# A change to a kernel

A Trainium2 kernel in Tile. Each change is traced through the code before it is run; then its result is given, and at the end why.

## The inputs

From the reference program:

~~~python
D_MODEL = 1024
BATCH = 1
SEQ = 2048
DEPTH = 1
DEC_BATCH = 1
DEC_SEQ = 64
PAST_LEN = 512
CHUNK = 64
D_A = D_MODEL
D_B = D_MODEL
D_MIX = D_A + D_B
CONV_A_W = 3
CONV_B_W = 4
SSM_HEADDIM = 64
SSM_HEADS = D_B // SSM_HEADDIM
SSM_GROUPS = 4
D_STATE = 128
D_XBC = D_B + 2 * SSM_GROUPS * D_STATE
SPLITS = [D_A, D_A, D_A, D_A, D_B, D_XBC, SSM_HEADS]
D_IN_PROJ = sum(SPLITS)
EPS = 1e-5
kernel_name = "hybrid_shortconv_ssd_stream_step"
_first_inputs = setup_inputs
_narrow_inputs = setup_inputs
~~~

The reference program's inputs, by name, type and shape:

~~~text
x_prompt: float32 [1, 2048, 1024]
x_sample: float32 [1, 64, 1024]
state_conv_a: float32 [1, 1, 2, 1024]
state_conv_b: float32 [1, 1, 3, 2048]
state_ssm: float32 [1, 1, 16, 64, 128]
c_prompt: float32 [1, 1024]
c_sample: float32 [1, 1024]
w_mod: float32 [1, 1024, 3072]
b_mod: float32 [1, 3072]
norm_in_w: float32 [1, 1024]
w_in: float32 [1, 1024, 7184]
conv_a_w: float32 [1, 3, 1024]
norm_a_w: float32 [1, 1024]
conv_b_w: float32 [1, 4, 2048]
conv_b_b: float32 [1, 2048]
dt_bias: float32 [1, 16]
a_log: float32 [1, 16]
d_skip: float32 [1, 16]
norm_b_w: float32 [1, 1024]
w_out: float32 [1, 2048, 1024]
norm_f_w: float32 [1024]
~~~

## The kernel

This version passes the check below. Parts that the changes do not touch are left out, as marked.

~~~python
from contextlib import ExitStack
import concourse.bass as bass
import concourse.tile as tile
from concourse import mybir
from concourse._compat import with_exitstack
F32 = mybir.dt.float32
F32R = mybir.dt.float32r
AF = mybir.ActivationFunctionType
ALU = mybir.AluOpType
D = 1024
NP_TOK = 2048
NS_TOK = 64
NTOK = NP_TOK + NS_TOK
KT = D // 128
NCH = 17
NH = 16
EPS = 1e-5
BLOCKS = [(0, 384, 0), (384, 384, 0), (768, 512, 0), (1280, 384, 0), (1664, 384, 64)]
# ... lines 19 to 27 left out
):
    nc = tc.nc
    PE, ACT, DVE, POOL, SP = nc.tensor, nc.scalar, nc.vector, nc.gpsimd, nc.sync
    x_prompt, x_sample = x_prompt[0], x_sample[0]
    w_mod, w_in, w_out = w_mod[0], w_in[0], w_out[0]
# ... lines 33 to 35 left out
    def pool(stack, name, bufs=1, **kw):
        return stack.enter_context(tc.tile_pool(name=name, bufs=bufs, **kw))
# ... lines 38 to 40 left out
    va_d = dram.tile([NCH, 128, 8, 128], F32, tag="va_d", name="va_d")
    r_d = dram.tile([NCH * NH, 128], F32, tag="r_d", name="r_d")
    g_d = dram.tile([2, D], F32, tag="g_d", name="g_d")
# ... lines 44 to 46 left out
    ident, umask = cst[:, 0:128], cst[:, 128:256]
# ... lines 48 to 53 left out
    cvec = const.tile([128, 2, KT], F32, tag="cvec", name="cvec")
# ... lines 55 to 59 left out
    mhalf = const.tile([128, 1], F32, tag="mhalf", name="mhalf")
    stats = pool(ctx, "stats", bufs=4)
# ... lines 62 to 71 left out
    def rsqrt_mean(ss, n, out):
        ms = stats.tile([128, 1], F32, tag="ms", name="ms")
        DVE.tensor_scalar(out=ms[:n], in0=ss, scalar1=1.0 / D, scalar2=EPS, op0=ALU.mult, op1=ALU.add)
        POOL.tensor_tensor(out=out, in0=ms[:n], in1=mhalf[:n], op=ALU.pow)
    wo = {}
    def phase_project():
# ... lines 78 to 80 left out
        hhi, hlo = [None] * KT, [None] * KT
        def open_h(name, ks):
            big = pool(hstack, name, side="right", reuse_waits="tile")
            for k in ks:
# ... lines 85 to 87 left out
        def bank(no=None):
            if no is None:
                no = ring.pop(0)
                ring.append(no)
            return psum.tile([128, 512], F32, tag=f"bank{no}", name=f"bank{no}")
        for no in range(8):
            bank(no)
        wp = pool(stack, "wp", bufs=1, reuse_waits="tile")
        wring = {"raw": [0, 1], "whi": [0, 1, 2, 3], "wlo": [0, 1, 2, 3]}
        def wtile(kind, shape, dtype, name):
            no = wring[kind].pop(0)
            wring[kind].append(no)
            return wp.tile(shape, dtype, tag=f"{kind}{no}", name=name)
        bp = pool(stack, "bp", bufs=2, reuse_waits="tile")
        def load_w(col, n=128):
            raw = wtile("raw", [128, KT, 128], F32, "raw")
            SP.dma_start(out=raw[:, :, 0:n], in_=w_in[:, col:col + n].rearrange("(k p) f -> p k f", p=128))
            return raw
        def split(raw, hi, lo):
            ACT.copy(out=hi, in_=raw)
            DVE.tensor_tensor(out=lo, in0=raw, in1=hi.bitcast(F32), op=ALU.subtract)
        def split_w(raw):
            hi = wtile("whi", [128, KT, 128], F32R, "whi")
            lo = wtile("wlo", [128, KT, 128], F32R, "wlo")
            split(raw, hi, lo)
            return hi, lo
        open_h("ha", range(4))
        start = ExitStack()
        xp = pool(start, "xp", bufs=7, reuse_waits="tile")
        mods = ExitStack()
# ... lines 118 to 124 stand in the diff
        def load_x(blk):
            b0, npr, nsm = blk
            parts = [(i * 128, 128, x_prompt[b0 + i * 128:b0 + (i + 1) * 128, :]) for i in range(npr // 128)]
            if nsm:
                parts.append((npr, nsm, x_sample))
            out = []
            for off, n, src in parts:
                t = xp.tile([128, D], F32, tag="xt", name="xt")
# ... lines 133 to 148 stand in the diff
                PE.transpose(pt[:, off:off + n], t[:n, k * 128:(k + 1) * 128], ident[:n, :n])
            return pt
        def make_h(blk, k, pt):
            b0, npr, nsm = blk
            h32 = bp.tile([128, 512], F32, tag="acc", name="h32")
            for s, o, n in ((0, 0, npr), (1, npr, nsm)):
                if n:
                    ACT.activation(out=hhi[k][:, b0 + o:b0 + o + n], in_=pt[:, o:o + n], func=AF.Identity,
                                   scale=scol[:, k, s:s + 1], bias=bcol[:, k, s:s + 1])
                    DVE.tensor_scalar(out=h32[:, o:o + n], in0=pt[:, o:o + n], scalar1=scol[:, k, s:s + 1],
                                      scalar2=bcol[:, k, s:s + 1], op0=ALU.mult, op1=ALU.add)
# ... lines 160 to 162 left out
        def load_piece(g, j):
            t = mp.tile([128, 2, 512], F32, tag="praw", name="praw", bufs=8)
            SP.dma_start(out=t, in_=w_mod.rearrange("(p k) n -> p k n", k=KT)[:, 2 * j:2 * j + 2, g * 512:(g + 1) * 512])
            return t
        def mod_native(pieces):
            ps = bank()
            for j, raw in enumerate(pieces):
                for i in range(2):
                    kk = 2 * j + i
                    PE.matmul(ps[0:2, :], cvec[:, :, kk], raw[:, i, :], start=(kk == 0), stop=(kk == KT - 1))
            return ps
        def mod_group(pieces):
            ps = bank()
            for j, raw in enumerate(pieces):
                hi = mp.tile([128, 2, 512], F32R, tag="phi", name="phi", bufs=3)
                lo = mp.tile([128, 2, 512], F32R, tag="plo", name="plo", bufs=3)
                split(raw, hi, lo)
                for i in range(2):
                    kk = 2 * j + i
                    PE.matmul(ps[0:4, :], cw[:, kk, 0:4], hi[:, i, :], start=(kk == 0), stop=False)
                    PE.matmul(ps[0:4, :], cw[:, kk, 2:6], lo[:, i, :], start=False, stop=(kk == KT - 1))
            return ps
        def mod_half(half, ps2, r):
            pm = bank()
            pm4 = pm[:, 0:8 * r].rearrange("p (a k s) -> p a k s", a=2, s=r)
            for a, ps in enumerate(ps2):
                mrow = mp.tile([4, 512], F32, tag="mrow", name="mrow")
                ACT.copy(out=mrow[0:r], in_=ps[0:r, :])
                for j in range(4):
                    PE.transpose(pm4[:, a, j, :], mrow[0:r, j * 128:(j + 1) * 128], ident[0:r, 0:r])
            m = stats.tile([128, 2, 4, 4], F32, tag="mcol", name="mcol", bufs=1)
            ks = slice(4 * half, 4 * half + 4)
            DVE.tensor_copy(out=m[:, :, :, 0:r], in_=pm4)
            if r == 4:
                DVE.tensor_tensor(out=m[:, :, :, 0:2], in0=m[:, :, :, 0:2], in1=m[:, :, :, 2:4], op=ALU.add)
            for a, col in ((0, bcol), (1, scol)):
                bm = ini[:, 64 + 8 * a + 4 * half:68 + 8 * a + 4 * half].unsqueeze(2).to_broadcast([128, 4, 2])
                DVE.tensor_tensor(out=col[:, ks, :], in0=m[:, a, :, 0:2], in1=bm, op=ALU.add)
            nin = par[:, 120 + 4 * half:124 + 4 * half].unsqueeze(2).to_broadcast([128, 4, 2])
            DVE.scalar_tensor_tensor(out=scol[:, ks, :], in0=scol[:, ks, :], scalar=1.0, in1=nin, op0=ALU.add, op1=ALU.mult)
        def project(w, blk, ps=None, ks=range(KT)):
# ... lines 204 to 206 left out
            hi, lo = w
# ... lines 208 to 217 left out
        def conv(row, wcol, taps, o, n):
            acc = bp.tile([128, 512], F32, tag="acc", name="acc")
# ... lines 220 to 224 left out
        def xbc_tile(t):
# ... lines 226 to 233 left out
            def evac(i, ps):
# ... lines 235 to 246 left out
                acc = conv(row, lambda k: cb_w(k, t), 4, b0, n)
# ... lines 248 to 298 left out
                out = bp.tile([128, 512], F32, tag="acc" if alt else "out", name="va_out", bufs=2 if alt else 3)
# ... lines 300 to 303 left out
                        DVE.tensor_copy(out=mix["va"][:, 7, 0:nsm], in_=out[:, npr:npr + nsm])
# ... lines 305 to 315 left out
        def dt_parts():
# ... lines 317 to 328 left out
            def split_dt():
                raw, w = held["raw"], held["w"]
# ... lines 331 to 343 left out
            def softplus():
# ... lines 345 to 347 left out
                pt = [bank(), bank()]
                for c in range(NCH):
                    n = 128 if c < 16 else 64
                    PE.transpose(pt[c // 12][:n, (c % 12) * 32:(c % 12) * 32 + 32], dtT[:, c * 128:c * 128 + n], ident[0:32, 0:32])
                DVE.memset(raw_t[:, 16, :], 0.0)
                for b, c0, c1, n in ((0, 0, 12, 128), (1, 12, 16, 128), (1, 16, 17, 64)):
                    v = pt[b][:, 0:384].rearrange("p (c w) -> p c w", w=32)[:n, c0 - 12 * b:c1 - 12 * b, :]
                    DVE.tensor_tensor(out=raw_t[:n, c0:c1, :], in0=v[:, :, 0:16],
                                      in1=bias[:n].unsqueeze(1).to_broadcast([n, c1 - c0, NH]), op=ALU.add)
                    DVE.tensor_tensor(out=raw_t[:n, c0:c1, :], in0=v[:, :, 16:32], in1=raw_t[:n, c0:c1, :], op=ALU.add)
# ... lines 358 to 360 left out
                DVE.tensor_scalar(out=q, in0=e, scalar1=2.0, scalar2=None, op0=ALU.add)
                DVE.reciprocal(out=q, in_=q)
                DVE.tensor_tensor(out=e, in0=e, in1=q, op=ALU.mult)
                DVE.tensor_tensor(out=q, in0=e, in1=e, op=ALU.mult)
                DVE.tensor_scalar(out=sr, in0=q, scalar1=2.0 / 15, scalar2=2.0 / 13, op0=ALU.mult, op1=ALU.add)
                for m in (11, 9, 7, 5, 3, 1):
                    DVE.tensor_tensor(out=sr, in0=sr, in1=q, op=ALU.mult)
                    DVE.tensor_scalar(out=sr, in0=sr, scalar1=2.0 / m, scalar2=None, op0=ALU.add)
                DVE.tensor_tensor(out=e, in0=e, in1=sr, op=ALU.mult)
                DVE.scalar_tensor_tensor(out=flat(dt_t), in0=flat(raw_t), scalar=0.0, in1=flat(e), op0=ALU.max, op1=ALU.add)
                DVE.tensor_scalar(out=av, in0=av, scalar1=-1.0, scalar2=None, op0=ALU.mult)
                DVE.tensor_tensor(out=raw_t, in0=dt_t, in1=av.unsqueeze(1).to_broadcast([128, NCH, NH]), op=ALU.mult)
                DVE.memset(raw_t[64:128, 16, :], 0.0)
                held["da"] = raw_t
            def decays():
                da = flat(held["da"])
                pc, pl = bank(), bank()
                PE.matmul(pc[:, 0:nn], umask, da, start=True, stop=True)
                PE.matmul(pl[:, 0:nn], ones, da, start=True, stop=True)
# ... lines 380 to 383 left out
            def turn():
                pt = bank()
                at = row_tile([128, 3, 128], "acum_t", True)
                for j, n in enumerate((128, 128, 16)):
                    PE.transpose(pt[:n, j * 128:(j + 1) * 128], flat(acum)[:, j * 128:j * 128 + n], ident)
                DVE.tensor_copy(out=at[:, 0:2, :], in_=pt[:, 0:256].rearrange("p (j t) -> p j t", t=128))
                DVE.tensor_copy(out=at[0:16, 2, :], in_=pt[0:16, 256:384])
                SP.dma_start(out=r_d[0:256, :].rearrange("(j p) t -> p j t", p=128), in_=at[:, 0:2, :])
                SP.dma_start(out=r_d[256:272, :], in_=at[0:16, 2, :])
            return load, split_dt, project_dt, softplus, decays, turn
        gate_held = {}
        def gate_load(i):
            g, j = i // 4, i % 4
# ... lines 397 to 418 stand in the diff
        def turn_state():
            it = gate_held["state"]
            ot = wtile("whi", [128, 8, 128], F32, "ssm_t")
            for hf in range(2):
                pt = bank()
                for j in range(4):
# ... lines 425 to 431 stand in the diff
        xs = load_x(BLOCKS[0])
        pieces = {0: [load_piece(0, j) for j in range(4)], 2: [load_piece(2, j) for j in range(4)]}
        o = 0
        for ap in (conv_a_w[0], norm_a_w, conv_b_w[0], conv_b_b, norm_b_w, norm_in_w):
            n = ap.shape[0] * ap.shape[1] // 128
            SP.dma_start(out=rows[o:o + n, :], in_=tile_rows(ap))
            o += n
        SP.dma_start(out=irow[0:16, :], in_=tile_rows(state_conv_a[0, 0]))
        SP.dma_start(out=irow[16:64, :], in_=tile_rows(state_conv_b[0, 0]))
        SP.dma_start(out=irow[64:80, :], in_=tile_rows(b_mod)[0:16, :])
        raws = {0: load_w(work[0][0])}
        pieces[1] = [load_piece(1, j) for j in range(4)]
        raws[1] = load_w(work[1][0])
        pieces[3] = [load_piece(3, j) for j in range(4)]
        POOL.memset(ones, 1.0)
        POOL.memset(mhalf, -0.5)
        POOL.memset(cw[:, :, 4:6].bitcast(F32), 0.0)
# ... lines 449 to 455 stand in the diff
        pt = bank()
        PE.transpose(pt[:, 0:128], rows, ident)
        PE.transpose(pt[:, 128:208], irow, ident[0:80, 0:80])
        DVE.tensor_copy(out=par, in_=pt[:, 0:128])
        DVE.tensor_copy(out=ini, in_=pt[:, 128:208])
        ws = {0: split_w(raws[0])}
# ... lines 462 to 499 stand in the diff
                if last and f == 1:
                    ws[NW] = split_w(raws.pop(NW))
        start.close()
        rpa = pool(stack, "rpa", bufs=1, reuse_waits="tile")
        rpb = pool(hstack, "rpb", bufs=2, side="right", reuse_waits="tile")
        def row_tile(shape, name, first):
# ... lines 506 to 541 stand in the diff
            order = (3, 2, 1, 0, 7, 6, 5, 4)
            for kn, k in enumerate(order):
                for (b0, npr, nsm), ps in zip(BLOCKS, pss):
                    n = npr + nsm
                    for q, (a, h) in enumerate(((hi, hhi), (hi, hlo), (lo, hhi))):
                        PE.matmul(ps[:, 0:n], a[:, k, :], h[k][:, b0:b0 + n],
                                  start=(kn == 0 and q == 0), stop=(kn == KT - 1 and q == 2))
            hstack.close()
            wop = pool(ctx, "wop", side="right", reuse_waits="tile")
            for k in reversed(range(16)):
                wo[k] = (wop.tile([128, D], F32R, tag=f"woh{k}", name=f"woh{k}"),
                         wop.tile([128, D], F32R, tag=f"wol{k}", name=f"wol{k}"))
            mix["sp1"] = pool(ctx, "sp1", side="right", reuse_waits="tile")
            raw_o = {}
            for kind in ("whi", "wlo"):
                wring[kind].pop()
            kinds = ["raw", "raw"] + ["whi", "wlo"] * 3
            def load_o(k):
                raw_o[k] = wtile(kinds[k % 8], [128, D], F32, "wo_raw")
                SP.dma_start(out=raw_o[k], in_=w_out[k * 128:(k + 1) * 128, :])
            prefetch(FIRST, 0)
            for k in range(8):
                load_o(k)
            decay(FIRST, 0)
# ... lines 566 to 577 stand in the diff
    mix = {}
    loads, held, vb_of = {}, {}, {}
    CHUNKS = [16] + list(range(16))
    FIRST = CHUNKS[0]
    def split_wo(k, raw):
        hi, lo = wo[k]
        nw = na_w(k) if k < 8 else nb_w(k - 8)
        ACT.activation(out=hi, in_=raw, func=AF.Copy, scale=nw)
        DVE.scalar_tensor_tensor(out=lo, in0=raw, scalar=nw, in1=hi.bitcast(F32), op0=ALU.mult, op1=ALU.subtract)
    def ntok(c):
        return 128 if c < 16 else 64
    def prefetch(c, hf):
        p = mix["sp1"]
        if c < 16:
            xb = p.tile([128, 8, 128], F32, tag="xb", name="xb", bufs=2)
            SP.dma_start(out=xb, in_=xb_d[c, :, hf])
            rb = p.tile([128, 8, 128], F32, tag="rb", name="rb")
            SP.dma_start(out=rb, in_=r_d[c * 16 + hf * 8:c * 16 + hf * 8 + 8, :].partition_broadcast(128))
            loads[c, hf] = [xb, rb]
            return
        xb = p.tile([128, 16, NS_TOK], F32, tag="xb", name="xb", bufs=2)
        rb = p.tile([128, 16, NS_TOK], F32, tag="rb", name="rb")
        lt = p.tile([128, 16, NS_TOK], F32, tag="lt", name="lt", bufs=2)
        SP.dma_start(out=rb, in_=r_d[256:272, 0:NS_TOK].partition_broadcast(128))
        SP.dma_start(out=xb, in_=xb_d[c, :, :, :, 0:NS_TOK].rearrange("p h s t -> p (h s) t"))
        for h in range(2):
            q = slice(8 * h, 8 * h + 8)
            loads[c, h] = [xb[:, q, :], rb[:, q, :]]
            held[c, h] = lt[:, q, :]
    def prefetch_z(c, hf):
        n = ntok(c)
        zt = mix["sp"].tile([128, 4, 128], F32, tag="zt", name="zt", bufs=2)
        SP.dma_start(out=zt[:, :, 0:n], in_=z_d[c, :, hf * 4:hf * 4 + 4, 0:n])
        loads[c, hf].append(zt)
    def decay(c, hf):
        n, h0 = ntok(c), hf * 8
        rb = loads[c, hf][1]
        if c == 16:
            lt = held[c, hf]
        else:
            lt = mix["sp1"].tile([128, 8, 128], F32, tag="lt", name="lt", bufs=2)
        for h in range(8):
            ACT.activation(out=lt[:n, h, 0:n], in_=rb[:n, h, 0:n], func=AF.Relu, scale=-1.0,
                           bias=acum[:n, c, h0 + h:h0 + h + 1])
        ACT.activation(out=lt[:n, :, 0:n], in_=lt[:n, :, 0:n], func=AF.Exp, scale=-1.0)
        held[c, hf] = lt
    def phase_mix():
        stack = ExitStack()
        psum = pool(stack, "ps2", bufs=5, space=bass.MemoryType.PSUM, reuse_waits="tile")
        sp = mix["sp"] = pool(stack, "sp", bufs=1, reuse_waits="tile")
        def bank(tag):
            return psum.tile([128, 512], F32, tag=tag, name=tag, bufs=5 if tag == "sd" else 3)
        def prefetch_va(c):
            va = sp.tile([128, 8, 128], F32, tag="va", name="va")
            SP.dma_start(out=va[:, :, 0:ntok(c)], in_=va_d[c, :, :, 0:ntok(c)])
            return va
        def prefetch_x(c):
            xr = sp.tile([128, D], F32, tag="xr", name="xr", bufs=2)
            SP.dma_start(out=xr[:ntok(c)], in_=x_prompt[c * 128:c * 128 + 128, :] if c < 16 else x_sample)
            return xr
# ... lines 638 to 646 left out
        def ssd1(c, hf):
# ... lines 648 to 673 left out
        def ssd2(c, hf):
            n = ntok(c)
            xb = loads[c, hf][0]
            lt, et, bc, xd, xe = held[c, hf]
            py, ps = bank("sd"), bank("sd")
            py4 = py.rearrange("p (s t) -> p s t", t=128)
            po4 = None
            for j in range(4):
                for e in range(2):
                    PE.matmul(py4[64 * e:64 * e + 64, j, 0:n], xd[:n, 2 * j + e, :], lt[:n, 2 * j + e, 0:n],
                              start=True, stop=True)
            if c:
                po4 = bank("sd").rearrange("p (s t) -> p s t", t=128)
                for j in range(4):
                    PE.matmul(po4[:, j, 0:n], state[:, hf, j * 128:(j + 1) * 128], xb[:, 6 + j // 2, 0:n],
                              start=True, stop=True)
            for g in range(2):
                PE.matmul(ps[:, g * 256:(g + 1) * 256], bc[:n, g, :],
                          xe[:n, 4 * g:4 * g + 4, :].rearrange("p h q -> p (h q)"), start=True, stop=True)
            held[c, hf] = et, py4, po4, ps
        def join1(c, hf):
            n = ntok(c)
            xb = loads[c, hf][0]
            et, py4, po4, ps = held[c, hf]
            yt = sp.tile([128, 4, 128], F32, tag="yt", name="yt", bufs=2)
            for j in range(4):
                DVE.scalar_tensor_tensor(out=yt[:, j, 0:n], in0=xb[:, j, 0:n], scalar=dcol[:, 4 * hf + j:4 * hf + j + 1],
                                         in1=py4[:, j, 0:n], op0=ALU.mult, op1=ALU.add)
            if c:
                DVE.tensor_tensor(out=et[:, :, 0:n], in0=po4[:, :, 0:n], in1=et[:, :, 0:n], op=ALU.mult)
                DVE.tensor_tensor(out=yt[:, :, 0:n], in0=yt[:, :, 0:n], in1=et[:, :, 0:n], op=ALU.add)
            held[c, hf] = yt, ps
        def join2(c, hf):
            n, h0 = ntok(c), hf * 8
            yt, ps = held.pop((c, hf))
            zt = loads.pop((c, hf))[2]
            if hf == 0:
                vb_of[c] = sp.tile([128, 8, 128], F32, tag="vb", name="vb")
            st = state[:, hf, :]
            if c:
                DVE.tensor_tensor(out=st.rearrange("p (h q) -> p h q", q=64), in0=st.rearrange("p (h q) -> p h q", q=64),
                                  in1=cdec[:, c, h0:h0 + 8].unsqueeze(2).to_broadcast([128, 8, 64]), op=ALU.mult)
                DVE.tensor_tensor(out=st, in0=ps, in1=st, op=ALU.add)
            else:
                DVE.tensor_copy(out=st, in_=ps)
            DVE.tensor_tensor(out=vb_of[c][:, 4 * hf:4 * hf + 4, 0:n], in0=yt[:, :, 0:n], in1=zt[:, :, 0:n], op=ALU.mult)
        def store_state(dst):
            for hf in range(2):
                ot = sp.tile([128, 4, 128], F32, tag="yt", name="ssm_out", bufs=2)
                pt = bank("sd")
                for j in range(4):
                    PE.transpose(pt[:, j * 128:(j + 1) * 128], state[:, hf, j * 128:(j + 1) * 128], ident)
                ACT.copy(out=ot, in_=pt.rearrange("p (j t) -> p j t", t=128))
                SP.dma_start(out=dst[0, 0].rearrange("(t e) q n -> (e q) t n", e=2)[:, 4 * hf:4 * hf + 4, :], in_=ot)
        def split_act(v, n, tag):
            hl = sp.tile([128, 2, 8, 128], F32R, tag=tag, name=tag)
            ACT.copy(out=hl[:, 0, :, 0:n], in_=v[:, :, 0:n])
            return hl
        def split_dve(v, n, hl, tag):
            DVE.tensor_tensor(out=hl[:, 1, :, 0:n], in0=v[:, :, 0:n], in1=hl[:, 0, :, 0:n].bitcast(F32), op=ALU.subtract)
            ACT.activation(out=v[:, :, 0:n], in_=v[:, :, 0:n], func=AF.Square)
            sq = stats.tile([128, 128], F32, tag="sq" + tag, name="sq" + tag, bufs=1)
            DVE.tensor_reduce(out=sq[:, 0:n], in_=v[:, :, 0:n].rearrange("p s t -> p t s"),
                              axis=mybir.AxisListType.X, op=ALU.add)
            return sq
        def inv_rms(sq, n, tag):
            pr = bank("sd")
            PE.matmul(pr[:n, 0:1], sq[:, 0:n], ones[:, 0:1], start=True, stop=True)
            r = stats.tile([128, 1], F32, tag=tag, name=tag, bufs=2)
            rsqrt_mean(pr[:n, 0:1], n, r[:n])
            return r
        def out_mm(hl, k0, c, nn):
            n = ntok(c)
            ps = bank("mm")
            for k in range(8):
                hi, lo = wo[k0 + k]
                for i, (a, w) in enumerate(((0, hi), (0, lo), (1, hi))):
                    PE.matmul(ps[:n], hl[:, a, k, 0:n], w[:, nn * 512:(nn + 1) * 512],
                              start=(k == 0 and i == 0), stop=(k == 7 and i == 2))
            return ps
        def take_a(c, ps, r):
            n = ntok(c)
            t = sp.tile([128, 512], F32, tag="t", name="t", bufs=2)
            ACT.activation(out=t[:n], in_=ps[:n], func=AF.Copy, scale=r[:n])
            return t
        def take_b(c, nn, t, ps, r, xr, ss):
            n, s = ntok(c), slice(nn * 512, (nn + 1) * 512)
            DVE.scalar_tensor_tensor(out=t[:n], in0=ps[:n], scalar=r[:n], in1=t[:n], op0=ALU.mult, op1=ALU.add)
            DVE.tensor_tensor(out=t[:n], in0=t[:n], in1=gate[:n, s], op=ALU.mult)
            DVE.tensor_tensor(out=xr[:n, s], in0=xr[:n, s], in1=t[:n], op=ALU.add)
            ACT.activation(out=t[:n], in_=xr[:n, s], func=AF.Square, accum_out=ss[:n, nn:nn + 1])
        def finish(c, xr, ss):
            n = ntok(c)
            DVE.tensor_tensor(out=ss[:n, 0:1], in0=ss[:n, 0:1], in1=ss[:n, 1:2], op=ALU.add)
            rf = stats.tile([128, 1], F32, tag="rf", name="rf")
            rsqrt_mean(ss[:n, 0:1], n, rf[:n])
            DVE.scalar_tensor_tensor(out=xr[:n], in0=xr[:n], scalar=rf[:n], in1=nf[:n], op0=ALU.mult, op1=ALU.mult)
            SP.dma_start(out=y_prompt[c * 128:c * 128 + 128, :] if c < 16 else y_sample, in_=xr[:n])
        state = mix["state"]
        prefetch_z(FIRST, 0)
        for e in range(2):
# ... lines 775 to 814 stand in the diff
            more = nxt is not None
            ra = inv_rms(sqa, n, "ra")
            vb = vb_of.pop(c)
            vbh = split_act(vb, n, "vbh")
            if more:
                prefetch(nxt, 1)
                prefetch_z(nxt, 1)
            if pending:
                pending[0]()
            if more:
                va = prefetch_va(nxt)
                ssd1(nxt, 0)
            sqb = split_dve(vb, n, vbh, "vbh")
            if pending:
                pending[1]()
            if ci == 1:
# ... lines 831 to 838 stand in the diff
            if more:
                ssd2(nxt, 0)
                decay(nxt, 1)
            t0 = take_a(c, pa, ra)
            if more:
                join1(nxt, 0)
                ssd1(nxt, 1)
                join2(nxt, 0)
                if nx2 is not None:
                    prefetch(nx2, 0)
                    prefetch_z(nx2, 0)
            pa = out_mm(vah, 0, c, 1)
            rb_ = inv_rms(sqb, n, "rb")
            if more:
                ssd2(nxt, 1)
            t1 = take_a(c, pa, ra)
            if more:
                vah = split_act(va, ntok(nxt), "vah")
                sqa = split_dve(va, ntok(nxt), vah, "vah")
                join1(nxt, 1)
                join2(nxt, 1)
                if nx2 is not None:
                    decay(nx2, 0)
            ss = stats.tile([128, 2], F32, tag="fs", name="fs", bufs=2)
# ... lines 863 to 873 stand in the diff
            f()
        stack.close()
    with tc.manual_schedule():
        phase_project()
        phase_mix()
_INS = ["x_prompt", "x_sample", "state_conv_a", "state_conv_b", "state_ssm", "c_prompt", "c_sample",
        "w_mod", "b_mod", "norm_in_w", "w_in", "conv_a_w", "norm_a_w", "conv_b_w", "conv_b_b",
        "dt_bias", "a_log", "d_skip", "norm_b_w", "w_out", "norm_f_w"]
_OUTS = [(1, 2048, 1024), (1, 64, 1024), (1, 1, 2, 1024), (1, 1, 3, 2048), (1, 1, 16, 64, 128),
         (1, 1, 2, 1024), (1, 1, 3, 2048), (1, 1, 16, 64, 128)]
def kernel(**inputs):
# ... lines 885 to 892 left out
    for name, a in [(n, _np.ascontiguousarray(inputs[n])) for n in _INS] + [("consts", consts)]:
        arrays[f"in_{name}_dram"] = a
        args.append(nc.dram_tensor(f"in_{name}_dram", a.shape, _mybir.dt.from_np(a.dtype), kind="ExternalInput").ap())
    for i, shape in enumerate(_OUTS):
        args.append(nc.dram_tensor(f"out_{i}_dram", shape, _mybir.dt.float32, kind="ExternalOutput").ap())
# ... lines 898 to 901 left out
~~~

## The check

Each version is built for the chip and then run in the instruction-level simulator with its race detector on. The run must end, and the outputs must be finite and agree with the reference within bounds. A version can fail by a data race, a semaphore race, a deadlock, NaN or inf, wrong values, a read of memory that it has not written, or a refusal by the build. The simulator fills memory that was never written with NaN and refuses most reads of bytes that still belong to an earlier tile. Tile gives a tile its slot at its first write; tiles of one tag take their slots in the order in which the code first writes them, while other ready work may be reordered; a deadlock over slots is found when the kernel is built.

## Change 1, to the kernel above

~~~diff
--- before.py
+++ after.py
@@ -118,7 +118,7 @@
         mp = pool(mods, "mp", bufs=2, side="right", reuse_waits="tile")
         rows = mp.tile([128, 128], F32, tag="rows", name="rows", bufs=1)
         irow = mp.tile([80, 128], F32, tag="irow", name="irow", bufs=1)
-        cw = mp.tile([128, KT, 6], F32R, tag="cw", name="cw", bufs=1)
+        cw = wp.tile([128, KT, 6], F32R, tag="cw", name="cw")
         SP.dma_start(out=cst, in_=consts)
         for s, cv in enumerate((c_prompt, c_sample)):
             SP.dma_start(out=cvec[:, s, :], in_=cv.rearrange("o (p k) -> p (o k)", k=KT))
@@ -133,16 +133,24 @@
                 SP.dma_start(out=t[:n], in_=src)
                 out.append((off, n, t))
             return out
-        def prep_x(xs):
-            for off, n, t in xs:
-                ss = stats.tile([128, 2], F32, tag="ss", name="ss")
+        def prep_sums(xs):
+            ss = stats.tile([128, 4, 2], F32, tag="ss", name="ss", bufs=2)
+            if any(n < 128 for _, n, _ in xs):
+                POOL.memset(ss, 1.0)
+            for i, (off, n, t) in enumerate(xs):
                 for h in range(2):
                     junk = bp.tile([128, 512], F32, tag="g", name="junk", bufs=1)
-                    ACT.activation(out=junk[:n], in_=t[:n, h * 512:(h + 1) * 512], func=AF.Square, accum_out=ss[:n, h:h + 1])
-                DVE.tensor_tensor(out=ss[:n, 0:1], in0=ss[:n, 0:1], in1=ss[:n, 1:2], op=ALU.add)
-                rstd = stats.tile([128, 1], F32, tag="rstd", name="rstd")
-                rsqrt_mean(ss[:n, 0:1], n, rstd[:n])
-                DVE.tensor_scalar(out=t[:n], in0=t[:n], scalar1=rstd[:n], scalar2=None, op0=ALU.mult)
+                    ACT.activation(out=junk[:n], in_=t[:n, h * 512:(h + 1) * 512], func=AF.Square,
+                                   accum_out=ss[:n, i, h:h + 1])
+            return ss
+        def prep_scale(xs, ss):
+            w = len(xs)
+            ms = stats.tile([128, 4], F32, tag="ms4", name="ms4", bufs=2)
+            DVE.tensor_tensor(out=ms[:, 0:w], in0=ss[:, 0:w, 0], in1=ss[:, 0:w, 1], op=ALU.add)
+            DVE.tensor_scalar(out=ms[:, 0:w], in0=ms[:, 0:w], scalar1=1.0 / D, scalar2=EPS, op0=ALU.mult, op1=ALU.add)
+            POOL.tensor_tensor(out=ms[:, 0:w], in0=ms[:, 0:w], in1=mhalf.to_broadcast([128, w]), op=ALU.pow)
+            for i, (off, n, t) in enumerate(xs):
+                DVE.tensor_scalar(out=t[:n], in0=t[:n], scalar1=ms[:n, i:i + 1], scalar2=None, op0=ALU.mult)
         def turn_x(xs, k, pt=None):
             pt = pt or bank()
             for off, n, t in xs:
@@ -397,22 +405,37 @@
             raw = wtile("raw", [128, 2, 512], F32, "raw_gate")
             col = 2 * D + g * 512
             SP.dma_start(out=raw, in_=w_mod.rearrange("(p k) n -> p k n", k=KT)[:, 2 * j:2 * j + 2, col:col + 512])
-            gate_held["raw"] = raw
+            gate_held[i] = raw
+        def gate_split(i):
+            hi = wtile("whi", [128, 2, 512], F32R, "ghi")
+            lo = wtile("wlo", [128, 2, 512], F32R, "glo")
+            split(gate_held.pop(i), hi, lo)
+            gate_held["w"] = hi, lo
         def gate_part(i):
-            g, j = i // 4, i % 4
-            raw = gate_held["raw"]
+            j = i % 4
+            hi, lo = gate_held["w"]
             if j == 0:
                 gate_held["no"] = ring.pop(0)
                 gate_held["ps"] = bank(gate_held["no"])
             ps = gate_held["ps"]
-            for kk in range(2):
-                PE.matmul(ps[0:2, :], cvec[:, :, 2 * j + kk], raw[:, kk, :], start=(j == 0 and kk == 0), stop=(j == 3 and kk == 1))
+            for q in range(2):
+                kk = 2 * j + q
+                PE.matmul(ps[0:4, :], cw[:, kk, 0:4], hi[:, q, :], start=(kk == 0), stop=False)
+                PE.matmul(ps[0:4, :], cw[:, kk, 2:6], lo[:, q, :], start=False, stop=(kk == KT - 1))
             if j == 3:
-                gb = bp.tile([2, 512], F32, tag="out", name="gb", bufs=3)
-                SP.dma_start(out=gb, in_=b_mod[:, 2 * D + g * 512:2 * D + (g + 1) * 512].partition_broadcast(2).rearrange("p o n -> p (o n)"))
-                DVE.tensor_tensor(out=gb, in0=ps[0:2, :], in1=gb, op=ALU.add)
-                SP.dma_start(out=g_d[:, g * 512:(g + 1) * 512], in_=gb)
+                g4 = gate_held["g4"] = bp.tile([4, 512], F32, tag="acc", name="g4")
+                DVE.tensor_copy(out=g4, in_=ps[0:4, :])
                 ring.append(gate_held["no"])
+        def gate_join(g):
+            g4 = gate_held["g4"]
+            gb = bp.tile([2, 512], F32, tag="out", name="gb", bufs=3)
+            SP.dma_start(out=gb, in_=b_mod[:, 2 * D + g * 512:2 * D + (g + 1) * 512].partition_broadcast(2).rearrange("p o n -> p (o n)"))
+            sel = stats.tile([4, 2], F32, tag="sel", name="sel", bufs=1)
+            DVE.tensor_tensor(out=sel, in0=ident[0:4, 0:2], in1=ident[0:4, 2:4], op=ALU.add)
+            pg = bank()
+            PE.matmul(pg[0:2, :], sel, g4, start=True, stop=True)
+            DVE.tensor_tensor(out=gb, in0=pg[0:2, :], in1=gb, op=ALU.add)
+            SP.dma_start(out=g_d[:, g * 512:(g + 1) * 512], in_=gb)
         def load_state():
             it = gate_held["state"] = wtile("raw", [128, 8, 128], F32, "ssm_in")
             SP.dma_start(out=it, in_=state_ssm[0, 0].rearrange("(t e) q n -> (e q) t n", e=2))
@@ -425,7 +448,7 @@
                     PE.transpose(pt[:, j * 128:(j + 1) * 128], it[:, 4 * hf + j, :], ident)
                 DVE.tensor_copy(out=ot[:, 4 * hf:4 * hf + 4, :], in_=pt.rearrange("p (j t) -> p j t", t=128))
             SP.dma_start(out=s0_d, in_=ot.rearrange("p j t -> p (j t)"))
-        NW = 4
+        NW, G0 = 4, 27
         work = [z_tile(t) for t in range(8)] + [xbc_tile(t) for t in range(16)]
         for t in range(8):
             work += a_tiles(t)
@@ -449,7 +472,7 @@
         cv = cvec.rearrange("p s k -> p k s")
         ACT.copy(out=cw[:, :, 2:4], in_=cv)
         DVE.tensor_tensor(out=cw[:, :, 0:2], in0=cv, in1=cw[:, :, 2:4].bitcast(F32), op=ALU.subtract)
-        prep_x(xs)
+        prep_scale(xs, prep_sums(xs))
         pms = [mod_native(pieces[0])]
         pts = [turn_x(xs, k, bank(k)) for k in range(4)]
         pms.append(mod_native(pieces[2]))
@@ -462,38 +485,42 @@
         mod_half(0, pms, 2)
         for k in range(4):
             make_h(BLOCKS[0], k, pts[k])
+        xs_next = load_x(BLOCKS[1])
         for i in (2, 3):
             raws[i] = load_w(work[i][0])
         half = {0: project(ws[0], BLOCKS[0], bank(0), range(4))}
         pms = [mod_group(pieces[1])]
         ws[1] = split_w(raws[1])
         half[1] = project(ws[1], BLOCKS[0], bank(1), range(4))
-        xs_next = load_x(BLOCKS[1])
         pms.append(mod_group(pieces[3]))
         for i in (2, 3):
             ws[i] = split_w(raws[i])
             half[i] = project(ws[i], BLOCKS[0], bank(i), range(4))
+        prep_scale(xs_next, prep_sums(xs_next))
         mod_half(1, pms, 4)
         mods.close()
         open_h("hb", range(4, KT))
         for k in range(4, KT):
             make_h(BLOCKS[0], k, turn_x(xs, k))
-        prep_x(xs_next)
+        xs_next2 = load_x(BLOCKS[2])
         for b in range(len(BLOCKS)):
             last = b + 1 == len(BLOCKS)
             xs = xs_next
             if b == 1:
                 ring.extend(range(4))
-            if b + 2 < len(BLOCKS):
-                xs_next = load_x(BLOCKS[b + 2])
+            xs_next = xs_next2
             for f in range(NW):
                 if not last:
                     for k in (2 * f, 2 * f + 1):
                         make_h(BLOCKS[b + 1], k, turn_x(xs, k))
                 ps = project(ws[f], BLOCKS[b], half[f], range(4, KT)) if b == 0 else project(ws[f], BLOCKS[b])
                 work[f][1](b, ps)
+                if f == 1 and b + 2 < len(BLOCKS):
+                    ss = prep_sums(xs_next)
                 if f == 2 and b + 2 < len(BLOCKS):
-                    prep_x(xs_next)
+                    prep_scale(xs_next, ss)
+                if f == 3 and b + 3 < len(BLOCKS):
+                    xs_next2 = load_x(BLOCKS[b + 3])
                 if last and f == 0:
                     raws[NW] = load_w(work[NW][0])
                     raws[NW + 1] = load_w(work[NW + 1][0])
@@ -506,36 +533,30 @@
             return (rpa if first else rpb).tile(shape, F32, tag="row", name=name)
         dt_load, dt_split, dt_project, dt_softplus, dt_decays, dt_turn = dt_parts()
         nwork = len(work)
+        hooks = {(5, -1): [dt_load], (6, 1): [dt_split], (7, -1): [dt_project], (8, 0): [dt_softplus],
+                 (9, 0): [dt_decays], (9, 3): [dt_turn], (10, -1): [load_state], (10, 2): [turn_state]}
+        for g in range(8):
+            i = G0 + g
+            hooks.setdefault((i, -1), []).append(lambda g=g: gate_load(g))
+            hooks.setdefault((i + 1, 0), []).append(lambda g=g: gate_split(g))
+            hooks.setdefault((i + 1, 3), []).append(lambda g=g: gate_part(g))
+            if g % 4 == 3:
+                hooks.setdefault((i + 2, 0), []).append(lambda g=g: gate_join(g // 4))
+        def run(i, b):
+            for fn in hooks.get((i, b), ()):
+                fn()
         for i in range(NW, nwork):
             evac = work[i][1]
             if i + 1 < nwork:
                 ws[i + 1] = split_w(raws.pop(i + 1))
-            if i == 5:
-                dt_load()
-            if i == 6:
-                dt_split()
-            if i == 7:
-                dt_project()
-            if i == 8:
-                dt_softplus()
-            if i == 9:
-                dt_decays()
-            if i == 10:
-                dt_turn()
-            if 13 <= i < 21:
-                gate_part(i - 13)
-            if 12 <= i < 20:
-                gate_load(i - 12)
-            if i == 22:
-                load_state()
-            if i == 23:
-                turn_state()
+            run(i, -1)
             if i + 2 < nwork:
                 raws[i + 2] = load_w(work[i + 2][0])
             w = ws.pop(i)
             if i + 1 < nwork:
                 for b in range(len(BLOCKS)):
                     evac(b, project(w, BLOCKS[b]))
+                    run(i, b)
                 continue
             pss = [bank(b) for b in (5, 6, 7, 2, 3)]
             hi, lo = w
@@ -566,12 +587,12 @@
             decay(FIRST, 1)
             state = mix["state"] = mix["sp1"].tile([128, 2, 512], F32, tag="state", name="state")
             va = mix["va"] = mix["sp1"].tile([128, 8, NS_TOK], F32, tag="lt", name="va_s", bufs=2)
-            for k in range(14):
+            for k in range(12):
                 split_wo(k, raw_o.pop(k))
-                if k + 8 < 14:
+                if k + 8 < 12:
                     load_o(k + 8)
+            SP.dma_start(out=va[:, 0:7, :], in_=va_d[16, :, 0:7, 0:NS_TOK])
             SP.dma_start(out=state.rearrange("p a b -> p (a b)"), in_=s0_d)
-            SP.dma_start(out=va[:, 0:7, :], in_=va_d[16, :, 0:7, 0:NS_TOK])
             for b in (4, 0, 1, 2, 3):
                 evac(b, pss[b])
         stack.close()
@@ -775,40 +796,82 @@
             SP.dma_start(out=dcol[64 * e:64 * e + 64, :],
                          in_=d_skip.rearrange("o (j e) -> o e j", e=2)[0, e].partition_broadcast(64))
         prefetch_z(FIRST, 1)
-        va = mix["va"]
-        ssd1(FIRST, 0)
-        ssd2(FIRST, 0)
-        join1(FIRST, 0)
-        ssd1(FIRST, 1)
-        nxt = CHUNKS[1]
+        def late_wo(ks):
+            for k in ks:
+                raw = sp.tile([128, D], F32, tag="xr", name="wo_raw", bufs=2)
+                SP.dma_start(out=raw, in_=w_out[k * 128:(k + 1) * 128, :])
+                raw_o[k] = raw
+        raw_o = {}
+        late_wo((12, 13))
+        va, f, nxt, nx2 = mix["va"], FIRST, CHUNKS[1], CHUNKS[2]
+        n = ntok(f)
+        vah = split_act(va, n, "vah")
+        ssd1(f, 0)
+        sqa = split_dve(va, n, vah, "vah")
+        pa = out_mm(vah, 0, f, 0)
+        ra = inv_rms(sqa, n, "ra")
+        ssd2(f, 0)
+        t0 = take_a(f, pa, ra)
+        join1(f, 0)
+        ssd1(f, 1)
+        join2(f, 0)
         prefetch(nxt, 0)
         prefetch_z(nxt, 0)
-        vah = split_act(va, ntok(FIRST), "vah")
-        sqa = split_dve(va, ntok(FIRST), vah, "vah")
-        join2(FIRST, 0)
-        ssd2(FIRST, 1)
+        for k in (12, 13):
+            split_wo(k, raw_o[k])
+        late_wo((14, 15))
+        pa = out_mm(vah, 0, f, 1)
+        ssd2(f, 1)
+        t1 = take_a(f, pa, ra)
+        join1(f, 1)
+        join2(f, 1)
+        vb = vb_of.pop(f)
+        vbh = split_act(vb, n, "vbh")
+        sqb = split_dve(vb, n, vbh, "vbh")
+        decay(nxt, 0)
+        prefetch(nxt, 1)
+        prefetch_z(nxt, 1)
+        for k in (14, 15):
+            split_wo(k, raw_o[k])
+        va = prefetch_va(nxt)
+        xr = prefetch_x(f)
+        gate = sp.tile([128, D], F32, tag="gate", name="gate")
+        nf = sp.tile([128, D], F32, tag="nf", name="nf")
+        SP.dma_start(out=gate, in_=g_d[1].partition_broadcast(128))
+        SP.dma_start(out=nf, in_=norm_f_w.partition_broadcast(128))
+        store_state(ssm_s)
+        ssd1(nxt, 0)
+        rb_ = inv_rms(sqb, n, "rb")
+        pb0 = out_mm(vbh, 8, f, 0)
+        ss = stats.tile([128, 2], F32, tag="fs", name="fs", bufs=2)
+        ssd2(nxt, 0)
+        decay(nxt, 1)
+        vah = split_act(va, ntok(nxt), "vah")
+        join1(nxt, 0)
+        ssd1(nxt, 1)
+        join2(nxt, 0)
+        take_b(f, 0, t0, pb0, rb_, xr, ss)
+        sqa = split_dve(va, ntok(nxt), vah, "vah")
+        prefetch(nx2, 0)
+        prefetch_z(nx2, 0)
+        pb1 = out_mm(vbh, 8, f, 1)
+        ssd2(nxt, 1)
+        join1(nxt, 1)
+        join2(nxt, 1)
+        decay(nx2, 0)
         pt = bank("sd")
         PE.transpose(pt[:, 0:128], stash, ident)
-        tail = sp.tile([128, 128], F32, tag="t", name="tail", bufs=2)
-        DVE.tensor_copy(out=tail, in_=pt[:, 0:128])
+        tail = sp.tile([128, 128], F32, tag="yt", name="tail", bufs=2)
+        ACT.copy(out=tail, in_=pt[:, 0:128])
         SP.dma_start(out=tile_rows(conv_b_p[0, 0]), in_=tail[0:48, :])
         SP.dma_start(out=tile_rows(conv_b_s[0, 0]), in_=tail[48:96, :])
         SP.dma_start(out=tile_rows(conv_a_p[0, 0]), in_=tail[96:112, :])
         SP.dma_start(out=tile_rows(conv_a_s[0, 0]), in_=tail[112:128, :])
-        for k in (14, 15):
-            raw = sp.tile([128, D], F32, tag="xr", name="wo_raw", bufs=2)
-            SP.dma_start(out=raw, in_=w_out[k * 128:(k + 1) * 128, :])
-            split_wo(k, raw)
-        decay(nxt, 0)
-        xr = prefetch_x(FIRST)
-        gate = sp.tile([128, D], F32, tag="gate", name="gate")
-        nf = sp.tile([128, D], F32, tag="nf", name="nf")
-        SP.dma_start(out=gate, in_=g_d[1].partition_broadcast(128))
-        SP.dma_start(out=nf, in_=norm_f_w.partition_broadcast(128))
-        join1(FIRST, 1)
-        join2(FIRST, 1)
-        pending = None
-        for ci, c in enumerate(CHUNKS):
+        def ends(c, t, ps, r, xr, ss):
+            return (lambda: take_b(c, 1, t, ps, r, xr, ss)), (lambda: finish(c, xr, ss))
+        pending = ends(f, t1, pb1, rb_, xr, ss)
+        xr = prefetch_x(nxt)
+        for ci, c in list(enumerate(CHUNKS))[1:]:
             n = ntok(c)
             nxt = CHUNKS[ci + 1] if ci + 1 < NCH else None
             nx2 = CHUNKS[ci + 2] if ci + 2 < NCH else None
@@ -831,8 +894,6 @@
                 SP.dma_start(out=gate, in_=g_d[0].partition_broadcast(128))
             if more:
                 xr_next = prefetch_x(nxt)
-            if ci == 0:
-                store_state(ssm_s)
             if ci == NCH - 1:
                 store_state(ssm_p)
             pa = out_mm(vah, 0, c, 0)
@@ -863,11 +924,7 @@
             pb0 = out_mm(vbh, 8, c, 0)
             take_b(c, 0, t0, pb0, rb_, xr, ss)
             pb1 = out_mm(vbh, 8, c, 1)
-            def end1(c=c, t=t1, ps=pb1, r=rb_, xr=xr, ss=ss):
-                take_b(c, 1, t, ps, r, xr, ss)
-            def end2(c=c, xr=xr, ss=ss):
-                finish(c, xr, ss)
-            pending = (end1, end2)
+            pending = ends(c, t1, pb1, rb_, xr, ss)
             if more:
                 xr = xr_next
         for f in pending:
~~~

### Trace

1. Hunks in order.
 - `cw` moves from `mp` to `wp` (192 bytes per partition).
 - `prep_x` becomes `prep_sums` and `prep_scale` (tags `ss`, `ms4`, bufs 2).
 - The gate path gains `gate_split` (`whi`, `wlo`), four-row PSUM sums, `g4` (tag `acc`), and `gate_join` with `sel` and one bank.
 - `NW, G0 = 4, 27`.
 - `load_x` calls move and `xs_next2` appears.
 - Hooks replace the `if i ==` list.
 - `split_wo` covers 12 tiles in project; tiles 12 and 13 move to mix through `xr`.
 - The first chunk's output leaves the loop, `tail` takes tag `yt`, `ends` builds the pending pair.

2. `cw`: does it outlive `mods.close()` for the gate matmuls at items 28 to 35? `wp` belongs to `stack`, which closes after the last item. The POOL memset, ACT copy and DVE subtract write columns 4:6, 2:4 and 0:2, so all six exist. No total can be formed; growth from `cw` is 192 bytes on that side.

3. `prep_sums`: are rows 64:128 of the sample column read unwritten? Block 4 has parts 128, 128, 128, 64, so `any(n < 128)` holds and `POOL.memset(ss, 1.0)` comes first. For three full parts `ss[:, 0:3, :]` is covered by `accum_out`. The POOL pow is SBUF only, and its consumer is another engine that Tile makes wait. Closed.

4. `xp`, 7 slots. Blocks 0 and 1 hold 3+3. Block 2 (4 tiles) is loaded after `turn_x(xs, 7)` of block 0: 3+4. At b=0, f=3, block 1 has been turned through k=7 before block 3 loads: 4+3. At b=1, f=3, block 4 loads: 3+4. At b=2 no load. At b=3 `xs` is block 4, already scaled at b=2, f=2. Every block is scaled before being turned.

5. Raw ring in the gate phase. Item i: `gate_load(g)` takes slot A, `load_w(i+2)` slot B. At item i+1 `gate_load(g+1)` wants A before `gate_split(g)` is written in program order. A cycle? The DMA stands at the head of SP, while the split runs on ACT and DVE with operands already loaded. The start of the passing kernel already loads `raws[3]` before `split_w(raws[1])`, so the builder takes this pattern. Keys `gate_held[i]` keep the two raws apart. The evac of b=0 ahead of the split is partly left out; from what is printed, tag `out` has 3 buffers, so one tile needs no store queued behind the blocked load.

6. `whi` ring, 4 slots: w(i+1), gate, w(i+2), gate. The slot of w(i+1) returns at w(i+3), written in item i+2, after item i+1 is done. Gate halves are read at (i+1, 3) and reused two items later. Sound.

7. Gate arithmetic. Rows 0:2 receive c_lo·w_hi plus c_hi·w_lo, rows 2:4 c_hi·w_hi. `sel` is 1 at (0,0), (2,0), (1,1), (3,1), so `pg` is the full sum. `start=(kk == 0)` occurs once and the group holds its own bank through `gate_held["no"]`.

8. `g4` in tag `acc`, 2 slots: written at (31,3), read at (32,0) after evacs (31,4) and (32,0). Could a second `acc` tile between them block DVE ahead of `sel`? That would be a cycle. The deciding lines of `a_tiles` are left out; `alt` shows that an output may take one `acc`. One such tile fits the other slot; the printed lines do not show two. The same holds at (35,3) and (36,0). Open, not found.

9. The dt hooks. `turn` at (9,3) takes `row_tile(..., True)` in `rpa`, one slot, while item 9's row is live to b=4. If that row were in `rpa`, the copy would wait on a later evac. Softplus at (8,0) likewise now follows an evac. Which pool holds each row is left out. Data order is kept: split (6,1), project (7,-1), softplus (8,0), decays (9,0), turn (9,3), and `r_d` is read far later.

10. State: `load_state` (10,-1), raw read at (10,2), the slot is next wanted at item 11. `s0_d` is stored long before `state` loads.

11. Mix, `xr`: 12 and 13 fill two slots, both are split before 14 and 15 are copied in, those are split before `prefetch_x(f)` and `prefetch_x(nxt)`. The matmul on `wo[8..15]` comes after all splits. In the loop `xr_next` at ci=1 follows `pending[1]`.

12. `lt`: the FIRST tile is one slot, `va_s` the other. `decay(nxt, 0)` follows `ssd2(f, 1)`; `decay(nxt, 1)` follows `split_dve(va)`. `xb`: `prefetch(nxt, 1)` follows `join1(f, 1)`. `zt`: each third load follows the matching `join2`. `vb`: `join2(nxt, 0)` follows `split_dve(vb)`.

13. `rb` has one slot and `prefetch(nxt, 1)` precedes `ssd1(nxt, 0)`, which may read it. If SP blocks there, do intervening items need SP? The splits of 14 and 15 use loads issued earlier, and `store_state` fills two free `yt` slots without waiting on its DMAs. `ssd1` then frees SP. No cycle appears.

14. State values: `store_state(ssm_s)` stands after `join2(f, 1)` and before `join2(nxt, 0)`; chunk 0 skips the state read and copies. `gate` holds `g_d[1]` until `pending[0]` at ci=1, and the reload is after it.

15. PSUM: `mm` has three buffers; at ci=1 only `pb1` is live before `pa`. `sd` has five: `ssd2` takes 3 and `join1` releases two before `join2`, in the loop's own order. `t`: t0 ends in `take_b(f, 0)` and t1 in pending. `tail` takes a `yt` slot after `join2(nxt, 1)`.

16. No printed line yields wrong data. The riskiest new access is `g4` held in `acc` across two evacs, with the moved dt row tiles next; the two slots of `acc` answer one extra tile. The forecast is a pass, with a slot deadlock as the main alternative.

Verdict before the run: it passes the check (chance of passing: 66 in 100).

### Result

The version deadlocked.

~~~text
DeadlockException: Deadlock detected!
Tile raw_gate_6338 (needed by I-6339, InstDMACopy from kernel.py::407) is waiting for a slot of tag 'raw1' of pool 'wp' (bufs=1); all of that tag's slots are held by raw_gate_6178.
If the tiles on a line above must be live at the same time, raise bufs= for their tag or give some of them another tag.
  line 955, in kernel: with _tile.TileContext(nc) as tc:
~~~

## Trying a fix

The message says that the DMA I-6339 of `gate_load`, filling raw_gate_6338, waits for `raw1`, held by raw_gate_6178, an earlier gate piece. `gate_load(g)` stands at (27 + g, -1), `gate_split(g)` at (28 + g, 0). The loop registers `gate_join(0)` for (32, 0) while g is 3, and `gate_split(4)` for the same key only while g is 4, so the join runs first. `gate_load(5)` at (32, -1) waits on SP for piece 4. Behind it on SP stands the join's load of `gb`; the DVE add into `gb` waits for that load, and the DVE subtract of `gate_split(4)` follows the add. Piece 4 is never released. The two tiles are most likely pieces 5 and 4. The `hooks.setdefault((i + 2, 0), [])` line sets this off. A repair can put the split first; registering joins after the loop does so without holding `g4` for another block. The second join, at (36, 0), meets no split.

~~~diff
--- before.py
+++ after.py
@@ -541,6 +541,6 @@
             hooks.setdefault((i + 1, 0), []).append(lambda g=g: gate_split(g))
             hooks.setdefault((i + 1, 3), []).append(lambda g=g: gate_part(g))
-            if g % 4 == 3:
-                hooks.setdefault((i + 2, 0), []).append(lambda g=g: gate_join(g // 4))
+        for g in (3, 7):
+            hooks.setdefault((G0 + g + 2, 0), []).append(lambda g=g: gate_join(g // 4))
         def run(i, b):
             for fn in hooks.get((i, b), ()):
~~~

At (32, 0) the split of piece 4 now precedes the join, so `raw1` comes free, SP passes the blocked load and then brings `gb`. No tile or byte is added. `g4` keeps its `acc` slot only past one split, and the message named no `acc` wait. Left over are the left-out evacs around (35, 3) and (36, 0), and the mix prologue, which the build may not have reached. A pass is likelier than a hidden second fault. Chance of passing: 76 in 100.

The patched version passed the check.

The pass confirms that the order inside the list for (32, 0) decided the deadlock; the patched version was not run on a chip. The patch cures the fault for the check and gives up nothing of the change: only `gate_join(0)` now follows `gate_split(4)`. Moving the registration of `gate_join(1)` changes no order, since (36, 0) holds no split. That the two tiles are pieces 5 and 4 remains likely, not printed.

## Why change 1 failed

A queue blocked on a slot must not carry, behind the blocked instruction, work that the slot's release needs. The rule follows from `tc.manual_schedule()`, under which each engine keeps its instructions in the order written, and from Tile's wait of a slot's next writer for the earlier tile's readers. A load written before the reader that frees its slot is harmless in itself: the later gate loads still stand that way in the patched version, and it passes.

In the starting kernel `gate_part(i - 13)`, the raw's only reader, stood before `gate_load(i - 12)`. The load of `gb` was issued inside that same call, so it too stood ahead of the next gate load on SP.

On a chip. The build stops while the instructions are being ordered, so no program exists and nothing reaches a chip.

The trace in hindsight. Step 5 went wrong. It asked the right question and closed it with "the split runs on ACT and DVE with operands already loaded". The split's operands were loaded, but what stands ahead of it on DVE was not examined at every g. The start-up case it leaned on, `raws[3]` loaded before `split_w(raws[1])`, differs: the printed lines between them issue no SP load that the split's engines must then consume.

The step looked at the evac of b=0 and did not write out the hook lists, which are all in print. Step 7 checked the join's arithmetic and the group's bank, and step 8 placed the join at (32,0) while watching only `g4` and `acc`.

The doubts of steps 8 and 9, `g4` across two evacs and the moved dt hooks, stand in the patched version with `g4` held slightly longer, so neither was a fault under this check.

To carry over. When work is moved into keyed hooks and a load is written before the reader that frees its slot, list the hooks at each shared key in append order. Check whether anything ahead of that reader on its engine needs, directly or through another engine, a DMA queued behind the blocked load.
